# A change to a kernel

A Trainium2 kernel in Tile. Each change is traced through the code before it is run; then its result is given, and at the end why.

## The inputs

From the reference program:

~~~python
D_MODEL = 1024
BATCH = 1
SEQ = 256
DEPTH = 2
HEAD_DIM = 64
GROUP_W = D_MODEL // 4
MIX_W = 4 * GROUP_W
DIFF_HEADS = GROUP_W // HEAD_DIM
DIFF_QK_DIM = HEAD_DIM // 2
CONV_W = GROUP_W
CONV_KERNEL = 31
GMLP_HEADS = GROUP_W // HEAD_DIM
GMLP_W = GROUP_W
CHUNK = 128
FOX_HEADS = GROUP_W // HEAD_DIM
FOX_W = GROUP_W
D_FF = ((8 * D_MODEL // 3 + 127) // 128) * 128
Q_BLOCK = 128
N_MOD = 9
EPS = 1e-6
NEG_INF = -1e30
DIFF_Q0 = 0
DIFF_K0 = DIFF_Q0 + DIFF_HEADS * 2 * DIFF_QK_DIM
DIFF_V0 = DIFF_K0 + DIFF_HEADS * 2 * DIFF_QK_DIM
CONV0 = DIFF_V0 + DIFF_HEADS * HEAD_DIM
GMLP0 = CONV0 + 2 * CONV_W
FOX_Q0 = GMLP0 + 2 * GMLP_W
FOX_K0 = FOX_Q0 + FOX_W
FOX_V0 = FOX_K0 + FOX_W
FOX_F0 = FOX_V0 + FOX_W
IN_COLS = FOX_F0 + FOX_HEADS
DIL_GROUPS = ((128, 1), (512, 4), (2048, 16))
HEADS_PER_DIL_GROUP = 4
N_HEADS_A = HEADS_PER_DIL_GROUP * len(DIL_GROUPS)
N_HEADS_B = 6
N_HEADS_C = 6
N_HEADS = N_HEADS_A + N_HEADS_B + N_HEADS_C
MIX_WIDTH = N_HEADS * HEAD_DIM
def setup_inputs(seed=0):
    out = dict(first_inputs(seed))
    for name, value in second_inputs(seed + 1).items():
        if name != "x":
            out[name + "_2"] = value
    return out
def setup_inputs(seed=0):
    import zlib
    import numpy as np
    out = dict(_drawn_inputs(seed))
    spreads = {}
    factors = {'diff_qk_g': 7.763,
     'diff_out_g': 5.028,
     'conv_b': 7.022,
     'conv_norm_g': 5.49,
     'conv_norm_b': 8.0,
     'gmlp_norm_g': 8.0,
     'gmlp_norm_b': 8.0,
     'gmlp_bs': 3.074,
     'fox_qk_g': 8.0}
    for name, (base, spread) in spreads.items():
        noise = np.random.default_rng([zlib.crc32(name.encode()), seed]).standard_normal(out[name].shape)
        drawn = base * np.exp(spread * noise) if base else spread * noise
        out[name] = jnp.asarray(drawn.astype(out[name].dtype))
    for name, factor in factors.items():
        out[name] = (out[name] * factor).astype(out[name].dtype)
    return out
~~~

## The kernel

This version passes the check below. Parts that the changes do not touch are left out, as marked.

~~~python
import math
from contextlib import ExitStack
import concourse.bass as bass
from concourse import mybir
from concourse._compat import with_exitstack
F = mybir.dt.float32
R = mybir.dt.float32r
AF = mybir.ActivationFunctionType
OP = mybir.AluOpType
AX = mybir.AxisListType
P = 128
D = 1024
S = 256
L = 2
DFF = 2816
DFF2 = 4096
NFB = DFF // 256
KT = D // P
NEG = -1e30
EPS = 1e-6
FFN_BLOCKS = [[(256 * b, 256), (DFF + 256 * b, 256)] for b in range(NFB)]
MIX_BLOCKS = [[(768, 512)], [(2304, 260)], [(1792, 512)], [(0, 512)], [(1280, 512)], [(512, 256)]]
MIX_OUT = [3, 2, 1, 0]
GROUPS = [2, 0, 1]
QKV_BLOCKS = [[(1536 * t + 512 * g, 512)] for g in GROUPS for t in range(3)]
GATE_BLOCKS = [[(4608 + 512 * i, 512)] for i in range(6)]
UP_BLOCKS = [[(512 * b, 512)] for b in range(8)]
ADA_ORDER = [v for i in range(3) for v in (3 * i + 1, 3 * i, 3 * i + 2)]
def width(block):
    return sum(n for _, n in block)
def in_sizes(blocks):
    return [2 * width(b) for b in blocks for _ in range(4)]
def out_sizes(k):
    return [1024] * (k // P)
def packed(sizes):
    at, where = 0, {}
    for name, n in sizes:
        where[name] = (at, n)
        at += n
    return where, at
COLS, NCOLS = packed([
    ("c", 8), ("norm_g", 48), ("ada_b", 144), ("norm_mix_2", 16), ("norm_mlp_2", 16), ("diff_qk_g", 4),
    ("diff_out_g", 2), ("conv_w", 124), ("conv_b", 4), ("conv_norm_g", 4), ("conv_norm_b", 4), ("gmlp_bs", 8),
    ("fox_qk_g", 4), ("fox_fb", 8), ("diff_lambda", 256)])
CON, NCON = packed([
    ("ident", 128), ("ones", 128), ("causal", 256), ("dil", 768), ("strict", 384), ("tail", 128), ("head", 128),
    ("cos", 32), ("sin", 32), ("pair", 128)])
TABLES = {
    AF.Exp: "natural_log_exp_and_others", AF.Ln: "natural_log_exp_and_others", AF.Silu: "silu_and_others",
    AF.Sigmoid: "sigmoid_and_others", AF.Gelu_apprx_tanh: "gelu_apprx_tanh_and_others",
}
class Plan:
    def __init__(self):
        self.clock = dict(pe=0.0, act=0.0, dve=0.0, pool=0.0, dma=0.0)
        self.written, self.read, self.mark, self.count = {}, {}, 0.0, 0
    @property
    def now(self):
        return self.clock["pe"]
    @staticmethod
    def box(ap):
        pitch = ap.ap[0][0]
        p, a = divmod(ap.offset, pitch)
        return p, p + ap.ap[0][1], a, a + 1 + sum(s * (n - 1) for s, n in ap.ap[1:])
    @staticmethod
    def meet(a, b):
        return a[0] < b[1] and b[0] < a[1] and a[2] < b[3] and b[2] < a[3]
    def stamps(self, table, ap):
        box = self.box(ap)
        return [stamp for b, stamp in table.get(ap.name, ()) if self.meet(box, b)]
    def put(self, table, ap, stamp):
        box = self.box(ap)
        kept = [e for e in table.get(ap.name, ()) if not (box[0] <= e[0][0] and e[0][1] <= box[1] and box[2] <= e[0][2] and e[0][3] <= box[3]
                                                         and (table is self.written or e[1][1] == stamp[1]))]
        table[ap.name] = kept + [(box, stamp)]
    def wrote(self, ap, t, eng):
        self.put(self.written, ap, (t, eng))
    def ready(self, ap):
        return max([t for t, _ in self.stamps(self.written, ap)], default=0.0) + 0.1
    def after(self, eng, stamp):
        t, by = stamp
        if by == eng:
            return t + (0.13 if eng == "dve" else 0.0)
        return t + (0.06 if eng == "pe" else 0.2 if by == "pe" else 0.14)
    def note(self, eng, cost, outs, ins):
        self.count += 1
        t = self.clock[eng]
        for a in ins + outs:
            for stamp in self.stamps(self.written, a):
                t = max(t, self.after(eng, stamp))
        for a in outs:
            for stamp in self.stamps(self.read, a):
                t = max(t, self.after(eng, stamp))
        t += cost
        self.clock[eng] = t
        for a in ins:
            self.put(self.read, a, (t, eng))
        for a in outs:
            self.wrote(a, t, eng)
        if eng != "pe":
            self.mark = max(self.mark, t + 0.1)
class Engine:
    def __init__(self, plan, key, eng):
        self.plan, self.key, self.eng, self.table = plan, key, eng, None
    def cost(self, op, out, ins, kw):
        n = 1
        for x in out.shape[1:]:
            n *= x
        n = n / 1000
        if self.key == "pe":
            if op == "transpose":
                return 0.11
            if ins[0].dtype == R:
                return 0.4219 * n
            return max(1.675 * n, 0.218)
        if self.key == "act":
            aps = sum(isinstance(kw.get(x), bass.AP) for x in ("scale", "bias", "accum_out"))
            return 0.05 + 0.88 * n + 0.093 * aps
        if self.key == "pool":
            return 0.47 if op == "tensor_tensor" else 0.16 if n < 0.1 else 0.1 + 3.0 * n
        if op == "reciprocal":
            return 0.07 + 6.4 * n
        if op == "scalar_tensor_tensor":
            return 0.13 + 1.04 * n
        if op == "bn_stats":
            return 0.34
        if op == "tensor_reduce":
            return 0.07 + 1.04 * ins[0].shape[1] * (ins[0].shape[2] if len(ins[0].shape) > 2 else 1) / 1000
        if op in ("tensor_scalar", "tensor_copy"):
            return 0.13 + (1.04 if str(ins[0].space) == bass.MemoryType.PSUM else 0.52) * n
        return 0.07 + 1.04 * n
    def __getattr__(self, op):
        fn = getattr(self.eng, op)
        def call(*args, **kw):
            if self.key == "act" and op == "activation":
                table = TABLES.get(args[2])
                if table not in (None, self.table):
                    self.eng.preload_act_table_set(table)
                    self.table = table
                    self.plan.note("act", 1.28, [], [])
            aps = [a for a in list(args) + list(kw.values()) if isinstance(a, bass.AP)]
            out = aps[0]
            outs = [out] + ([kw["accum_out"]] if isinstance(kw.get("accum_out"), bass.AP) else [])
            ins = [a for a in aps[1:] if a is not kw.get("accum_out")]
            self.plan.note(self.key, self.cost(op, out, ins, kw), outs, ins)
            return fn(*args, **kw)
        return call
class Ring:
    def __init__(self, pool, tag, n):
        self.pool, self.tag, self.n, self.free, self.count = pool, tag, n, n, 0
    def take(self, shape, dt=F):
        assert self.free > 0, self.tag
        self.free -= 1
        self.count += 1
        return self.pool.tile(shape, dt, name=f"{self.tag}{self.count}", tag=self.tag, bufs=self.n)
    def put(self, n=1):
        self.free += n
        assert self.free <= self.n, self.tag
    def has(self, n):
        return self.free >= n
class Background:
    def __init__(self, plan, width):
        self.plan, self.urgent, self.rest, self.width = plan, [], [], width
    def add(self, gen, urgent=False, due=0.0):
        e = [gen, due, self.urgent if urgent else self.rest]
        e[2].append(e)
        return e
    def step(self, e):
        self.plan.mark, n = 0.0, self.plan.count
        try:
            next(e[0])
            e[1] = max(e[1], self.plan.mark)
        except StopIteration:
            e[2].remove(e)
            e[2] = None
            return True
        return self.plan.count > n
    def tick(self):
        n = 0
        for e in self.urgent + self.rest[: self.width]:
            if e[2] is not None and e[1] <= self.plan.now:
                n += self.step(e)
        return n
    def idle(self):
        due = [e[1] for e in self.urgent + self.rest[: self.width] if e[1] > self.plan.now]
        self.plan.clock["pe"] = min(due + [self.plan.now + 0.2])
@with_exitstack
def two_blocks(ctx: ExitStack, tc, w, out, dbg=None, stages=99):
    nc = tc.nc
    pool = ctx.enter_context(tc.tile_pool(name="sb", bufs=1))
    psum = ctx.enter_context(tc.tile_pool(name="ps", bufs=1, space=bass.MemoryType.PSUM))
    ctx.enter_context(tc.manual_schedule())
    NRAW, NBASE, NMOST, NARENA, SPARE = 8, 18, 16, 40, 6
    SKEW = 8
    TAPS = 4
    APART = 3
    EARLY = 4
    FIRST = [1, 2, 4, 6, 8]
    WHOLE = (3, 5)
    plan = Plan()
    pe, ve, sc_, gp = (Engine(plan, k, e) for k, e in (("pe", nc.tensor), ("dve", nc.vector), ("act", nc.scalar), ("pool", nc.gpsimd)))
    arena = Ring(pool, "c4", NARENA)
    evr = Ring(pool, "ev", 4)
    smr = Ring(pool, "sm", 8)
    dlr = Ring(pool, "dl", 2)
    psr = Ring(psum, "bank", 8)
    bg = Background(plan, 4)
    serial = [0]
    def name(x):
        serial[0] += 1
        return f"{x}{serial[0]}"
    def stat(n=1):
        return pool.tile([P, 16], F, name=name("st"), tag="st", bufs=32)[:, :n]
    mine = dict(held=0, quota=3)
    def aux_free(n=1):
        return psr.free - max(0, mine["quota"] - mine["held"]) >= n
    def aux(shape=(P, 512)):
        return psr.take(list(shape))
    def room(n=1):
        return arena.free - max(0, NBASE - st["held"]) >= n
    def until(cond):
        while not cond():
            yield
    def ripe(*aps):
        return until(lambda: all(plan.ready(a) <= plan.now + 0.1 for a in aps))
    def wait(cond, what):
        n = 0
        while not cond():
            pump()
            if not bg.tick():
                bg.idle()
            flush()
            n += 1
            assert n < 20000, (what, st, arena.free, psr.free, mine, smr.free, dlr.free, evr.free, describe())
    def describe():
        o = []
        for e in bg.urgent + bg.rest:
            g, names = e[0], []
            while g is not None and hasattr(g, "gi_frame") and g.gi_frame:
                names.append((g.__name__, g.gi_frame.f_lineno))
                g = g.gi_yieldfrom
            o.append(names)
        return o
    def drain(entries):
        n = 0
        while True:
            left = [e for e in entries if e[2] is not None]
            if not left:
                return
            pump()
            moved = bg.tick()
            for e in left:
                if e[2] is bg.rest and e not in bg.rest[: bg.width] and e[1] <= plan.now:
                    moved += bg.step(e)
            if not moved:
                bg.idle()
            flush()
            n += 1
            assert n < 20000, (st, plan.clock, arena.free, psr.free, mine, smr.free, dlr.free, evr.free, describe(), [e[1] for e in bg.urgent + bg.rest])
    units = []
    def add(nm, l, sizes, whole=lambda i: False):
        at = 0
        for i, n in enumerate(sizes):
            units.append((w[nm][l, at * P:(at + n) * P].rearrange("(p n) -> p n", p=P), n, "whole" if whole(i) else None))
            at += n
    parts = []
    for l in range(L):
        for i in range(3):
            at = len(units)
            if i == 1:
                add("w_in", l, in_sizes(MIX_BLOCKS), lambda i: i // 4 in WHOLE)
                add("w_out", l, out_sizes(D), lambda i: True)
            else:
                add(f"ffn{i // 2 + 1}_w_in", l, in_sizes(FFN_BLOCKS))
                add(f"ffn{i // 2 + 1}_w_out", l, out_sizes(DFF))
            parts.append(units[at:])
    units.clear()
    for l in range(L):
        at = len(units)
        add("w_in_2", l, in_sizes(QKV_BLOCKS + GATE_BLOCKS))
        in_, units[at:] = units[at:], []
        units += in_[:4 * len(QKV_BLOCKS)]
        for i, (nm, k) in enumerate((("w_out_a_2", 256), ("w_out_b_2", 384), ("w_out_c_2", 384))):
            units += in_[4 * len(QKV_BLOCKS) + 8 * i:][:8]
            add(nm, l, out_sizes(k))
        add("w_o_2", l, out_sizes(D))
        add("w_up_2", l, in_sizes(UP_BLOCKS))
        add("w_down_2", l, out_sizes(DFF2))
    def modulation(l, *vs):
        return [(w["ada_w"][l, at * P:(at + 1024) * P].rearrange("(p n) -> p n", p=P), 1024, (l, v, k))
                for v in vs for k in range(KT) for at in [(v * KT + k) * 1024]]
    stream = []
    among = {0: (modulation(0, 2, 4, 3, 5, 7, 6), 0, 50), 2: (modulation(0, 8) + modulation(1, 1, 0, 2), 10, 60),
             3: (modulation(1, 4, 3, 5, 7, 6), 8, 60), 5: (modulation(1, 8), 12, 56)}
    for part, us in enumerate(parts):
        if part == 0:
            sc0, sh0 = modulation(0, 1), modulation(0, 0)
            for c in range(4):
                stream += [u for k in (2 * c, 2 * c + 1) for u in (sc0[k], sh0[k])] + [us[4 * b + c] for b in range(EARLY)]
            us = us[4 * EARLY:]
        extra, a, b = among.get(part, ([], 0, 1))
        k = 0
        for i, u in enumerate(us):
            while k < len(extra) and k < (i - a) * len(extra) / (b - a):
                stream.append(extra[k])
                k += 1
            stream.append(u)
        stream += extra[k:]
    stream += units
    st = dict(fetch=0, conv=0, raws=0, held=0, made=0, released=0, want=0, hurry=0)
    raw_of, chunks = {}, []
    def spare(n=1):
        return arena.free >= n and (st["held"] + n <= NBASE or arena.free >= n + SPARE)
    def fetch():
        while st["fetch"] < len(stream) and st["raws"] < NRAW and spare():
            ap, n = stream[st["fetch"]][:2]
            t = arena.take([P, 1024])
            nc.sync.dma_start(t[:, :n], ap)
            begin = max(plan.clock["dma"], plan.now)
            plan.clock["dma"] = begin + n * 1.42e-3
            plan.wrote(t, plan.clock["dma"] + 2.0, "dma")
            raw_of[st["fetch"]] = t
            st["fetch"] += 1
            st["raws"] += 1
            st["held"] += 1
    def next_raw():
        del raw_of[st["conv"]]
        st["conv"] += 1
        st["raws"] -= 1
    def pump(force=False, most=None, goal=None):
        while True:
            fetch()
            i = st["conv"]
            if i >= st["fetch"] or i == most or st["made"] == goal:
                return
            ap, n, what = stream[i]
            raw = raw_of[i]
            ahead = st["made"] - st["want"]
            if not force and (st["made"] < 4 * EARLY or plan.ready(raw) > plan.now + 0.3):
                return
            if what == "whole":
                chunks.append((raw, None))
                st["made"] += 1
                next_raw()
                continue
            if what is not None:
                if not ada_unit(raw, *what):
                    return
                arena.put()
                st["held"] -= 1
                next_raw()
                continue
            if st["made"] - st["released"] >= NMOST or not (spare(2) or (force and ahead <= 0 and arena.free >= 2)):
                return
            if not force and st["hurry"] and ahead >= 4:
                return
            late = max(plan.clock["act"], plan.clock["dve"]) - plan.now
            if not force and late > (0.5 if ahead >= 5 else 2.0 if ahead >= 3 else 4.0):
                return
            hi, lo = arena.take([P, 1024], R), arena.take([P, 1024], R)
            st["held"] += 1
            arena.put()
            sc_.copy(hi[:, :n], raw[:, :n])
            ve.tensor_tensor(lo[:, :n], raw[:, :n], hi[:, :n].bitcast(F), op=OP.subtract)
            chunks.append((hi, lo))
            st["made"] += 1
            next_raw()
    def chunk():
        i = st["want"]
        n = 0
        while len(chunks) <= i:
            pump(True, goal=min(i + 2, 4 * EARLY) if EARLY <= i < 4 * EARLY else i + 1 if i < EARLY else None)
            if len(chunks) <= i and not bg.tick():
                bg.idle()
            flush()
            n += 1
            assert n < 20000, (st, arena.free, describe())
        st["want"] += 1
        c = chunks[i]
        chunks[i] = None
        return c
    back = []
    def release(c):
        back.append(1 if c[1] is None else 2)
    def flush():
        for n in back:
            st["released"] += 1
            st["held"] -= n
            arena.put(n)
        back.clear()
    def tick():
        pump()
        bg.tick()
        flush()
    h = []
    col = pool.tile([P, NCOLS], F, name="col")
    nc.scalar.dma_start(col, w["cols"])
    for tt in range(2):
        h.append(pool.tile([P, D], F, name=f"h{tt}"))
    con = pool.tile([P, NCON], F, name="con")
    small = pool.tile([P, 2], F, name="small")
    gp.memset(small[:, 0:1], EPS)
    gp.memset(small[:, 1:2], -0.5)
    C = lambda nm, a=0, n=None: con[:, CON[nm][0] + a:CON[nm][0] + (a + n if n else CON[nm][1])]
    K = lambda nm, a=0, n=None: col[:, COLS[nm][0] + a:COLS[nm][0] + (a + n if n else COLS[nm][1])]
    ident, ones, eps = C("ident"), C("ones"), small[:, 0:1]
    ones_r = pool.tile([P, P], R, name="ones_r")
    cond = pool.tile([P, KT], F, name="cond")
    cond_row = pool.tile([P, D], F, name="cond_row")
    gains = pool.tile([P, 16], F, name="gains")
    ws = pool.tile([P, 4, P], F, name="ws")
    def layer_setup(l):
        g = gains[:, 8 * l:8 * l + 8]
        li = 0.8 - 0.6 * math.exp(-0.3 * l)
        ve.tensor_scalar(g[:, 0:1], K("diff_qk_g", 2 * l, 1), 32 ** -0.5, None, op0=OP.mult)
        ve.tensor_scalar(g[:, 1:2], K("diff_out_g", l, 1), 1.0 - li, None, op0=OP.mult)
        ve.tensor_scalar(g[:, 2:3], K("fox_qk_g", 2 * l, 1), 1.0, None, op0=OP.mult)
        ve.tensor_scalar(g[:64, 2:3], K("fox_qk_g", 2 * l, 1)[:64], 64 ** -0.5, None, op0=OP.mult)
        lv = K("diff_lambda", 128 * l, 128)
        pr, e = stat(2), stat(2)
        yield from until(lambda: evr.has(1))
        tmp = evr.take([P, 512])
        for j in range(2):
            ve.tensor_tensor(tmp[:, 32 * j:32 * j + 32], lv[:, 64 * j:64 * j + 32], lv[:, 64 * j + 32:64 * j + 64], op=OP.mult)
        ve.tensor_reduce(pr, tmp[:, :64].rearrange("p (a b) -> p a b", b=32), axis=AX.X, op=OP.add)
        evr.put()
        sc_.activation(e, pr, AF.Exp)
        ve.tensor_tensor(g[:, 3:4], e[:, 1:2], e[:, 0:1], op=OP.subtract)
        ve.tensor_scalar(g[:, 3:4], g[:, 3:4], li, None, op0=OP.subtract)
    def rpow(src, scale):
        n = src.shape[-1]
        a, b = stat(n), stat(n)
        sc_.activation(a, src, AF.Ln, scale=scale, bias=eps)
        sc_.activation(b, a, AF.Exp, scale=-0.5)
        return b
    def rpow_pool(src, scale):
        a, b = stat(1), stat(1)
        gp.tensor_scalar(a, src, scale, EPS, op0=OP.mult, op1=OP.add)
        gp.tensor_tensor(b, a, small[:, 1:2], op=OP.pow)
        return b
    ada_acc, mod_val, mod_there = {}, {}, {}
    def ada_unit(raw, l, v, kt):
        key = (l, v)
        if v % 3 != 2:
            t = mod_tile(l, v)
            ve.tensor_tensor_reduce(raw, raw, cond_row, scale=1.0, scalar=K("ada_b", 72 * l + 8 * v + kt, 1), op0=OP.mult, op1=OP.add,
                                    accum_out=t[:, kt:kt + 1])
            if kt + 1 in (FIRST if key in ((0, 0), (0, 1)) else [KT]):
                a = slice(mod_there[key], kt + 1)
                if v % 3 == 1:
                    ve.scalar_tensor_tensor(t[:, a], t[:, a], 1.0, K("norm_g", 24 * l + 8 * (v // 3) + a.start, a.stop - a.start),
                                            op0=OP.add, op1=OP.mult)
                mod_there[key] = a.stop
            return True
        if key not in ada_acc:
            if not room(3):
                return False
            ada_acc[key] = arena.take([P, D]), arena.take([P, D])
            br = ada_acc[key][1]
            nc.sync.dma_start(br[0:1], w["ada_b"][l:l + 1, v * D:(v + 1) * D])
            plan.wrote(br, plan.now + 3.0, "dma")
        acc, br = ada_acc[key]
        c = cond[:, kt:kt + 1]
        if kt == 0:
            ve.tensor_scalar(acc, raw, c, None, op0=OP.mult)
        else:
            ve.scalar_tensor_tensor(acc, raw, c, acc, op0=OP.mult, op1=OP.add)
        if kt == KT - 1:
            ve.tensor_tensor(acc[0:1], acc[0:1], br[0:1], op=OP.add)
            arena.put()
            bg.add(ada_reduce(l, v, acc), urgent=True, due=plan.ready(acc) + 2.0)
        return True
    def mod_tile(l, v):
        if (l, v) not in mod_val:
            mod_val[l, v], mod_there[l, v] = pool.tile([P, KT], F, name=f"mod{l}_{v}"), 0
        return mod_val[l, v]
    def ada_reduce(l, v, acc):
        yield from until(lambda: room(3))
        g, hi, lo = arena.take([P, D]), arena.take([P, D], R), arena.take([P, D], R)
        split(acc, hi, lo)
        arena.put()
        yield
        for hf in range(2):
            yield from until(aux_free)
            ps, s = aux(), slice(512 * hf, 512 * hf + 512)
            pe.matmul(ps, ones_r, hi[:, s], start=True, stop=False)
            pe.matmul(ps, ones_r, lo[:, s], start=False, stop=True)
            sc_.activation(g[:, s], ps, AF.Copy, scale=1.0 if v // 3 == 1 else 0.5)
            psr.put()
        arena.put(2)
        yield
        mod_val[(l, v)] = g
    class Normed:
        def __init__(self, mods=None, gain=None, keep=False, first=False):
            self.mods, self.gain, self.keep, self.first = mods, gain, keep, first
            self.e, self.xT, self.rs, self.x, self.ss = ([None, None] for _ in range(5))
            self.squares, self.halves, self.there = [0, 0], [0, 0], [[], []]
        def begin(self, tt):
            self.halves[tt] = 1
            if self.mods:
                self.square(tt)
            else:
                self.go(tt)
        def start(self, tt):
            first, self.halves[tt] = self.halves[tt] == 0, 2
            if self.mods or first:
                self.go(tt)
        def go(self, tt):
            self.e[tt] = bg.add(self.chain(tt), urgent=True, due=plan.now)
            bg.step(self.e[tt])
        def square(self, tt):
            hf = self.squares[tt]
            self.squares[tt] += 1
            if hf == 0:
                self.ss[tt] = stat(3)
            j = pool.tile([P, 512], F, name=name("junk"), tag="junk", bufs=1)
            sc_.activation(j, h[tt][:, 512 * hf:512 * hf + 512], AF.Square, accum_out=self.ss[tt][:, hf:hf + 1])
        def stats(self, tt):
            while self.squares[tt] < 2:
                self.square(tt)
            ss = self.ss[tt]
            ve.tensor_tensor(ss[:, 2:3], ss[:, 0:1], ss[:, 1:2], op=OP.add)
            self.rs[tt] = rpow_pool(ss[:, 2:3], 1.0 / D)
# ... lines 523 to 546 left out
        def finish(self, tt, k):
            wait(lambda: self.there[tt] and self.there[tt][-1] > k, "rows")
        def free(self):
            arena.put(6 if self.keep else 4)
    class Final(Normed):
        def __init__(self):
            Normed.__init__(self)
            self.g = None
        def begin(self, tt):
            if tt == 0:
                wait(room, "gains")
                self.g = arena.take([P, D])
                nc.scalar.dma_start(self.g, w["norm_final_2"][None, :].to_broadcast([P, D]))
            self.square(tt)
            self.gained(tt, 0)
        def gained(self, tt, hf):
            s = slice(512 * hf, 512 * hf + 512)
            ve.tensor_tensor(h[tt][:, s], h[tt][:, s], self.g[:, s], op=OP.mult)
        def start(self, tt):
            self.square(tt)
            self.gained(tt, 1)
            self.stats(tt)
            for hf in range(2):
                s = slice(512 * hf, 512 * hf + 512)
                if hf:
                    ve.tensor_scalar(h[tt][:, s], h[tt][:, s], self.rs[tt], None, op0=OP.mult)
                else:
                    sc_.activation(h[tt][:, s], h[tt][:, s], AF.Copy, scale=self.rs[tt])
                (nc.sync, nc.scalar)[hf].dma_start(out[tt * P:tt * P + P, s], h[tt][:, s])
    def to_xT(src, A, dst, mods=None, whole=None, there=None, have=lambda hf: True):
        hi, lo = dst
        banks = []
        def turn():
            hf = len(banks)
            yield from until(lambda: have(hf))
            yield from ripe(src[:, 512 * hf:512 * hf + 512])
            yield from until(aux_free)
            banks.append(aux((P, 4, P)))
            for j in range(4):
                k = 4 * hf + j
                pe.transpose(banks[-1][:, j], src[:, P * k:P * k + P], ident)
        yield from turn()
        B = None
        if mods:
# ... lines 591 to 593 left out
            A, B = mods[1]()
# ... lines 595 to 619 left out
    def first_xT(src, dst, mods, there):
# ... lines 621 to 633 left out
        for a in (slice(a, b) for a, b in zip([0] + FIRST, FIRST)):
            made = 0 if a.stop == 1 else 1 if a.stop == 2 else EARLY * (a.start // 2) + 2
            yield from until(lambda: mods[0](a.stop) and st["made"] >= made)
            A, B = mods[1]()
# ... lines 638 to 643 left out
    def split(src, hi, lo):
        sc_.copy(hi, src)
        ve.tensor_tensor(lo, src, hi.bitcast(F), op=OP.subtract)
    upcoming = []
    def rows_ready(tt, hf=1):
        if hf == 0:
            upcoming[0].begin(tt)
            return
        upcoming[0].start(tt)
        if tt == 1:
            upcoming.pop(0)
    def gemm_in(n_, blocks, evac):
        whole, nb = range(4), len(blocks)
        if st["want"] == 0:
            order = [(b, tt, whole[c:c + 1]) for c in whole for b in range(EARLY) for tt in range(2)]
            order += [(b, tt, whole) for b in range(EARLY, nb) for tt in range(2)]
            mine["quota"] = 8
        else:
# ... lines 662 to 697 left out
    def done_bank():
        psr.put()
        mine["held"] -= 1
    def gemm_out(nk, lhs, evac, skew, used=lambda k: None):
# ... lines 702 to 729 left out
        held = []
        apart = min(skew, APART)
        for tt in range(2):
            for i in range(skew):
# ... lines 734 to 753 left out
        def __init__(self, nk):
            self.t, self.nk, self.pend = {}, nk, {}
        def room(self, k):
            return k // 4 in self.t or room(2)
        def at(self, k):
            q = k // 4
            if q not in self.t:
                self.t[q] = (arena.take([P, 4, S], R), arena.take([P, 4, S], R))
            return self.t[q]
        def lhs(self, k, tt):
            drain(self.pend.pop(k, []))
            return tuple(t[:, k % 4, tt * P:tt * P + P] for t in self.t[k // 4])
        def used(self, k):
            if k % 4 == 3 or k == self.nk - 1:
                arena.put(2)
    def swiglu(n_, residual):
# ... lines 770 to 788 left out
        def evac(b, tt, ps):
            wait(lambda: evr.has(2), "ev")
            s, x = evr.take([P, 256]), evr.take([P, 256])
            sc_.activation(s, ps[:, :256], AF.Silu)
            ve.tensor_tensor(x, s, ps[:, 256:], op=OP.mult)
            done_bank()
            evr.put()
            hid.pend.setdefault(2 * b, []).append(bg.add(turn(b, tt, x), urgent=True, due=plan.ready(x)))
        gemm_in(n_, FFN_BLOCKS, evac)
        n_.free()
        gemm_out(2 * NFB, hid.lhs, residual, SKEW, hid.used)
    def residual_gated(key):
        def evac(tt, hf, ps):
            wait(lambda: key in mod_val and evr.has(1), "gate")
            t = evr.take([P, 512])
            hs = h[tt][:, 512 * hf:512 * hf + 512]
            ve.tensor_tensor(t, ps, mod_val[key][:, 512 * hf:512 * hf + 512], op=OP.mult)
            done_bank()
            ve.tensor_tensor(hs, hs, t, op=OP.add)
            evr.put()
            if tt == 1 and hf == 1:
                arena.put()
            rows_ready(tt, hf)
        return evac
    def residual_plain(tt, hf, ps):
        hs = h[tt][:, 512 * hf:512 * hf + 512]
        ve.tensor_tensor(hs, hs, ps, op=OP.add)
        done_bank()
        rows_ready(tt, hf)
    def dump(i):
        if dbg is not None:
            for tt in range(2):
                nc.sync.dma_start(dbg[i, tt * P:(tt + 1) * P], h[tt])
    def masked(dst, ps, mask, m, init=3e38):
        ve.tensor_tensor_reduce(dst, ps, mask, scale=-1.0, scalar=init, op0=OP.add, op1=OP.min, accum_out=m)
    def expo(x, m):
        l_ = stat(1)
        sc_.activation(x, x, AF.Exp, scale=-1.0, bias=m, accum_out=l_)
        return l_
# ... lines 828 to 857 left out
    def evac_copy(dst, src):
        if plan.clock["act"] < plan.clock["dve"]:
            sc_.copy(dst, src)
        else:
            ve.tensor_copy(dst, src)
    def transpose_p(tiles):
        for sm in tiles:
            yield from until(aux_free)
            bank = aux()
            for x in range(3):
                pe.transpose(bank[:, x * P:x * P + P], sm[:, x * P:x * P + P], ident)
            evac_copy(sm, bank[:, :384])
            psr.put()
        yield
    def times_v(o, vs, pts, first=True, last=True):
        for t, a, b in ((0, slice(0, S), slice(0, S)), (1, slice(P, S), slice(S, S + P))):
            for i in range(2):
                pe.matmul(o[64 * i:64 * i + 64, a], vs[i](t), pts[i][:, b], start=first and t == 0, stop=last and t == 1)
# ... lines 876 to 894 left out
    def mixing(l, n_, residual):
# ... lines 896 to 898 left out
        T = {"gates": 0}
        def o_dst(kt, n=1):
            t, k = oT[kt // 4], kt % 4
            return t[:, k] if n == 1 else t[:, k:k + n]
# ... lines 903 to 906 left out
        def conv_in(tt, ps):
# ... lines 908 to 913 left out
            def turn():
# ... lines 915 to 927 left out
                if T["in"] == 2:
                    yield
                    yield from conv()
            bgs["conv"].append(bg.add(turn(), urgent=True, due=plan.ready(y)))
        def conv():
            yield from until(lambda: room(1))
# ... lines 934 to 969 left out
        def layer_norm(src, dst):
            bs, mv = stat(6), stat(2)
            ve.bn_stats(bs, src)
            ve.bn_aggr(mv, bs)
            yield
            r = rpow(mv[:, 1:2], 1.0)
            yield
            ve.tensor_scalar(dst, src, mv[:, 0:1], r, op0=OP.subtract, op1=OP.mult)
        def qk_norm(ps, n, d, dst):
            yield from until(lambda: evr.has(1))
            q = evr.take([P, n * d])
            s = stat(n)
            sc_.activation(q, ps, AF.Square)
            ve.tensor_reduce(s, q.rearrange("p (n d) -> p n d", d=d), axis=AX.X, op=OP.add)
            evr.put()
            yield
            r = rpow(s, 1.0 / d)
            yield
            ve.tensor_tensor(dst, ps.rearrange("p (n d) -> p n d", d=d), r[:, :, None].to_broadcast([P, n, d]), op=OP.mult)
# ... lines 989 to 1013 left out
        def diff_v(tt, ps):
            if tt == 0:
                wait(lambda: room(1), "arena")
                T["dv"] = arena.take([P, 2, 256])
            sc_.copy(T["dv"][:, tt], ps[:, :256])
            done_bank()
            T[f"dv{tt}"] = True
# ... lines 1021 to 1054 left out
        def fox_v(tt, ps):
            if tt == 0:
                wait(lambda: room(1), "arena")
                T["fv"] = arena.take([P, 2, 256])
                T["fl"] = pool.tile([P, 2, 4], F, name=f"fl{l}")
# ... lines 1060 to 1065 left out
            sc_.activation(a, a, AF.Ln, bias=1.0)
            ve.scalar_tensor_tensor(T["fl"][:, tt], x, 0.0, a, op0=OP.min, op1=OP.subtract)
        def fox_qk(tt, ps):
            def turn():
# ... lines 1070 to 1102 left out
        def fox_pair(p):
            yield from until(lambda: T["fturn", 0][2] is None and T["fturn", 1][2] is None)
            yield from causal_pair([2 * p, 2 * p + 1], lambda i: T["fq"][0:65, i], lambda i: T["fk"][0:65, i],
                                   lambda i, t: T["fv"][:, t, 64 * i:64 * i + 64], o_dst(6 + p))
            T["fleft"] -= 1
            if T["fleft"] == 0:
                arena.put(3)
        def gmlp(tt, ps):
            if tt == 0:
                wait(lambda: room(1), "arena")
                T["uv"] = arena.take([P, 2, 512])
            sc_.activation(T["uv"][:, tt], ps, AF.Gelu_apprx_tanh)
            done_bank()
            if tt == 1:
                bgs["gmlp"].append(bg.add(spatial(), urgent=True, due=plan.ready(T["uv"])))
        def spatial():
            uv = T["uv"]
# ... lines 1120 to 1148 left out
        def evac(b, tt, ps):
            if b == 2 and tt == 0:
                ve.tensor_tensor(ws, ws, C("head")[:, None, :].to_broadcast([P, 4, P]), op=OP.mult)
            todo[b](tt, ps)
# ... lines 1153 to 1156 left out
        def lhs(k, tt):
            kt = order[k]
            if k % 2 == 0:
                drain(bgs[names[kt // 2]])
            return o_dst(kt)[:, tt * P:tt * P + P]
        gemm_out(8, lhs, residual, 4)
        arena.put(2)
    def second_layer(l, n_, n_mlp):
# ... lines 1165 to 1168 left out
        def head(t, i):
            return t[i // 8][64 * (i % 2):64 * (i % 2) + 64, (i % 8) // 2]
        def value(i, t):
            return V[i // 8][:, t, 64 * (i % 8):64 * (i % 8) + 64]
        def free_group(g):
            left[g] -= 1
            if left[g] == 0:
                arena.put(3)
        def qkv(b, tt, ps):
# ... lines 1178 to 1200 left out
            def turn():
                yield from until(aux_free)
                bank = aux((P, 4, P))
                for j in range(4):
                    pe.transpose(bank[:, j], z[:, 2 * j:2 * j + 2].rearrange("p n d -> p (n d)"), ident)
                evr.put()
                a = slice(tt * P, tt * P + P)
                if what == 0:
                    sc_.mul(dst[g][:, :, a], bank, 0.125)
                else:
                    evac_copy(dst[g][:, :, a], bank)
                psr.put()
            turns[g, what, tt] = bg.add(turn(), urgent=True, due=plan.ready(z))
        def transposed(g):
            return until(lambda: all(turns[g, i, tt][2] is None for i in range(2) for tt in range(2)))
        def out_tiles(br):
            if br not in oT:
                yield from until(lambda: room(2))
                if br not in oT:
                    oT[br] = arena.take([P, 3, S], R), arena.take([P, 3, S], R)
        def pair(g, i, br, p):
            yield from transposed(g)
            yield from out_tiles(br)
            yield from causal_pair([i, i + 1], lambda i: head(qT, i), lambda i: head(kT, i), value,
                                   (oT[br][0][:, p], oT[br][1][:, p]))
            free_group(g)
        def ready(g):
            if g == 1:
                for p in range(2):
                    done["a"].append(bg.add(dilated_pair(p)))
                    done["b"].append(bg.add(pair(1, 12 + 2 * p, "b", p)))
            if g == 2:
                for p in range(3):
                    done["c"].append(bg.add(stick_pair(p)))
                done["b"].append(bg.add(pair(2, 16, "b", 2)))
# ... lines 1236 to 1303 left out
            yield from until(lambda: aux_free(2))
            banks = [aux(), aux()]
            for u, ps in zip(us, banks):
                pe.matmul(ps[:, :S], C("tail"), u[:, :S], start=True, stop=False)
                pe.matmul(ps[:, P:S], ones, u[:, S:], start=False, stop=True)
                pe.matmul(ps[:, S:384], C("tail"), u[:, S:], start=True, stop=True)
            smr.put(2)
            yield
            for z, ps in zip(zs, banks):
                ve.tensor_tensor(z, z, ps[:, :384], op=OP.subtract)
                psr.put()
                sc_.activation(z, z, AF.Exp)
            yield
            yield from until(aux_free)
            o = aux()
            times_v(o, [lambda t, x=x: value(x, t) for x in heads], zs)
            smr.put(2)
            yield
            split(o[:, :S], oT["c"][0][:, p], oT["c"][1][:, p])
            psr.put()
            free_group(2)
        gates = {}
        def gate(b, tt, ps):
            if tt == 0:
                wait(lambda: room(1), "arena")
                gates[b] = arena.take([P, 2, 512])
            sc_.activation(gates[b][:, tt], ps, AF.Copy, scale=n_.rs[tt])
            done_bank()
        gemm_in(n_, QKV_BLOCKS, qkv)
        wait(lambda: room(2), "arena")
        merged = [arena.take([P, D]) for _ in range(2)]
        mT = [None, None]
        there, halves = [[], []], [0, 0]
        def turn(tt):
            st["hurry"] += 1
            yield from until(lambda: room(2))
            mT[tt] = arena.take([P, KT, P], R), arena.take([P, KT, P], R)
            yield from to_xT(merged[tt], None, mT[tt], there=there[tt], have=lambda hf: halves[tt] > hf)
            arena.put()
            st["hurry"] -= 1
        for bi, br in enumerate("abc"):
            gemm_in(n_, GATE_BLOCKS[2 * bi:2 * bi + 2], lambda b, tt, ps: gate(2 * bi + b, tt, ps))
            if bi == 2:
                n_.free()
            drain(done[br])
            for j in range(2):
                g = gates[2 * bi + j]
                sc_.activation(g, g, AF.Sigmoid)
            def y_evac(tt, hf, ps):
                m = merged[tt][:, 512 * hf:512 * hf + 512]
                if bi == 0:
                    ve.tensor_tensor(m, ps, gates[hf][:, tt], op=OP.mult)
                else:
                    wait(lambda: evr.has(1), "ev")
                    t = evr.take([P, 512])
                    ve.tensor_tensor(t, ps, gates[2 * bi + hf][:, tt], op=OP.mult)
                    ve.tensor_tensor(m, m, t, op=OP.add)
                    evr.put()
                done_bank()
                if bi == 2:
                    halves[tt] += 1
                if bi == 2 and hf == 0:
                    bg.add(turn(tt), urgent=True, due=plan.ready(m))
            nk = 2 if bi == 0 else 3
            gemm_out(nk, lambda k, tt: tuple(t[:, k, tt * P:tt * P + P] for t in oT[br]), y_evac, nk)
            arena.put(4)
        def lhs(k, tt):
            wait(lambda: len(there[tt]) > k // 4, "merged")
            return tuple(t[:, k] for t in mT[tt])
        gemm_out(8, lhs, residual_plain, 8)
        arena.put(4)
        dump(6 + 2 * l)
        if 7 + 2 * l >= stages:
            return False
        mlp(l, n_mlp)
        dump(7 + 2 * l)
        return 8 + 2 * l < stages
    def mlp(l, n_):
        hid = Hidden(32)
        def turn(b, tt, x):
            yield from until(aux_free)
            ps = aux((P, 4, P))
            for j in range(4):
                pe.transpose(ps[:, j], x[:, j * P:j * P + P], ident)
            evr.put()
            yield from until(lambda: hid.room(4 * b))
            hi, lo = hid.at(4 * b)
            a = slice(tt * P, tt * P + P)
            split(ps, hi[:, :, a], lo[:, :, a])
            psr.put()
        def evac(b, tt, ps):
            wait(lambda: evr.has(1), "ev")
            x = evr.take([P, 512])
            sc_.activation(x, ps, AF.Relu, scale=n_.rs[tt])
            done_bank()
            ve.tensor_tensor(x, x, x, op=OP.mult)
            hid.pend.setdefault(4 * b, []).append(bg.add(turn(b, tt, x), urgent=True, due=plan.ready(x)))
        gemm_in(n_, UP_BLOCKS, evac)
        n_.free()
        gemm_out(32, hid.lhs, residual_plain, SKEW, hid.used)
    norms = []
    for l in range(L):
        for i in range(3):
            norms.append(Normed(mods=((l, 3 * i + 1), (l, 3 * i)), keep=i == 1, first=not norms))
    for l in range(L):
        norms.append(Normed(gain=K("norm_mix_2", 8 * l, 8)))
        norms.append(Normed(gain=K("norm_mlp_2", 8 * l, 8)))
    upcoming += norms + [Final()]
    at = CON["causal"][0]
    def rows_in(tt):
        begin = max(plan.clock["dma"], plan.now)
        nc.sync.dma_start(h[tt], w["x"][tt * P:(tt + 1) * P])
        plan.clock["dma"] = begin + 1.45
        plan.wrote(h[tt], plan.clock["dma"] + 2.0, "dma")
        if tt == 0:
            nc.sync.dma_start(con[:, :at], w["const"][:, :at])
            plan.clock["dma"] += 0.4
            plan.wrote(con, plan.clock["dma"] + 2.0, "dma")
        def begins():
            yield from until(lambda: plan.ready(h[tt]) <= plan.now + 1.0)
            rows_ready(tt)
        bg.add(begins(), urgent=True)
    nc.scalar.dma_start(cond_row, w["c"].to_broadcast([P, D]))
    plan.clock["dma"] = 2.5
    plan.wrote(cond_row, 5.0, "dma")
    for tt in range(2):
        rows_in(tt)
    sc_.activation(cond_row, cond_row, AF.Silu)
    sc_.activation(cond, K("c"), AF.Silu)
    def late():
        yield from until(lambda: plan.now > 60.0)
        sc_.copy(ones_r, ones)
        nc.scalar.dma_start(con[:, at:], w["const"][:, at:])
    def begin(cond):
        while not cond():
            if not bg.tick():
                bg.idle()
    begin(lambda: all(len(norms[0].there[tt]) == 2 for tt in range(2)))
    pump(True, 4)
    begin(lambda: all(len(norms[0].there[tt]) == 3 for tt in range(2)))
    setup = [bg.add(late())]
    setup += [bg.add(layer_setup(l), due=60.0) for l in range(L)]
    def program():
        for l in range(L):
            for i in range(3):
                n_ = norms[3 * l + i]
                res = residual_gated((l, 3 * i + 2))
                if i == 1:
                    drain(setup)
                    mixing(l, n_, res)
                else:
                    swiglu(n_, res)
                dump(3 * l + i)
                if 3 * l + i + 1 >= stages:
                    return False
        for l in range(L):
            if not second_layer(l, norms[6 + 2 * l], norms[7 + 2 * l]):
                return False
        return True
    program()
def _lay(inputs):
    import numpy as np
    def lay_in(wt, blocks):
        parts = []
        for block in blocks:
            cols = np.concatenate([wt[:, a:a + n] for a, n in block], 1) if len(block) > 1 else wt[:, block[0][0]:block[0][0] + block[0][1]]
            parts.append(cols.reshape(4, 2, P, -1).transpose(0, 2, 1, 3).reshape(-1))
        return np.concatenate(parts)
    def lay_out(wt):
        return wt.reshape(-1)
    g = {k: np.asarray(v) for k, v in inputs.items()}
    a = {}
    each = lambda name, f: np.stack([f(g[name][l]) for l in range(L)])
    a["x"] = g["x"].reshape(S, D)
    a["c"] = g["c"].reshape(1, D)
    a["ada_w"] = each("ada_w", lambda t: np.concatenate([lay_out(m if v % 3 == 2 else m.T) for v in range(9) for m in [t[:, v * D:(v + 1) * D]]]))
    a["ada_b"] = g["ada_b"]
    for n in ("ffn1", "ffn2"):
        a[n + "_w_in"] = each(n + "_w_in", lambda t: lay_in(t, FFN_BLOCKS))
        a[n + "_w_out"] = each(n + "_w_out", lay_out)
    a["w_in"] = each("w_in", lambda t: lay_in(t, MIX_BLOCKS))
    a["w_out"] = each("w_out", lambda t: lay_out(np.concatenate([t[256 * p:256 * p + 256] for p in MIX_OUT])))
    a["w_in_2"] = each("w_in_2", lambda t: lay_in(t, QKV_BLOCKS + GATE_BLOCKS))
    for n in ("w_out_a_2", "w_out_b_2", "w_out_c_2", "w_o_2", "w_down_2"):
        a[n] = each(n, lay_out)
    a["w_up_2"] = each("w_up_2", lambda t: lay_in(t, UP_BLOCKS))
    a["norm_final_2"] = g["norm_final_2"]
    a["gmlp_ws"] = np.ascontiguousarray(g["gmlp_ws"].transpose(0, 3, 1, 2))
    a["gmlp_rows"] = np.stack([g["gmlp_norm_g"], g["gmlp_norm_b"]], 1)
    f32 = np.float32
    cols = np.zeros((P, NCOLS), f32)
    def put(name, t):
        at, n = COLS[name]
        cols[:, at:at + n] = t.reshape(P, n)
    feat = lambda t: t.reshape(-1, P).T
    put("c", feat(g["c"]))
    for n in ("norm_g", "ada_b", "norm_mix_2", "norm_mlp_2", "conv_b", "conv_norm_g", "conv_norm_b"):
        put(n, feat(g[n]))
    put("diff_qk_g", np.tile(g["diff_qk_g"].reshape(4, 32), (1, 4)).T)
    put("diff_out_g", np.tile(g["diff_out_g"], (1, 2)).T)
    put("conv_w", g["conv_w"].reshape(L, 31, 2, P).transpose(3, 0, 2, 1))
    put("gmlp_bs", g["gmlp_bs"].transpose(2, 0, 1))
    fox = np.ones((P, 4), f32)
    fox[:64] = g["fox_qk_g"].reshape(4, 64).T
    put("fox_qk_g", fox)
    put("fox_fb", np.tile(g["fox_fb"].reshape(1, 8), (P, 1)))
    put("diff_lambda", np.tile(g["diff_lambda"].reshape(1, 256), (P, 1)))
    a["cols"] = cols
    con = np.zeros((P, NCON), f32)
    def const(name, t):
        at, n = CON[name]
        con[:, at:at + n] = t
    i, j = np.arange(P)[:, None], np.arange(P)[None, :]
    no = lambda m: np.where(m, f32(0), f32(NEG))
    tri = no(j <= i)
    const("ident", (i == j))
    const("ones", 1.0)
    const("causal", np.concatenate([np.zeros((P, P), f32), tri], 1))
    dil = [no(j >= i), tri]
    for d in (4, 16):
        dil += [no((i - j) % d == 0), no(((i - j) % d == 0) & (j <= i))]
    const("dil", np.concatenate(dil, 1))
    strict = no(i < j)
    const("strict", np.concatenate([strict, np.zeros((P, P), f32), strict], 1))
    const("tail", (i >= j))
    const("head", (i <= j))
    inv = np.exp(f32(-math.log(500000.0)) * np.arange(0, 16, 2, dtype=f32) / f32(16)).astype(f32)
    ang = (np.arange(S, dtype=f32)[:, None] * inv[None, :]).astype(f32)
    cs, sn = np.cos(ang).astype(f32), np.sin(ang).astype(f32)
    both = lambda p, q: np.concatenate([p, q], 1).reshape(2, P, 16).transpose(1, 0, 2).reshape(P, 32)
    const("cos", both(cs, cs))
    const("sin", both(-sn, sn))
    const("pair", np.where((i // 64) == (j // 64), f32(1 / 64), f32(0)))
    a["const"] = con
    return {k: np.ascontiguousarray(v) for k, v in a.items()}
def kernel(**inputs):
    import concourse.bacc as _bacc
    import concourse.tile as _tile
    from concourse.bass_utils import run_bass_kernel_spmd as _run
    nc = _bacc.Bacc("TRN2", target_bir_lowering=False, num_devices=1, dynamic_dma_scratch_size=1024)
    arrays, args = {}, {}
    for name, a in _lay(inputs).items():
        arrays[f"in_{name}_dram"] = a
        args[name] = nc.dram_tensor(f"in_{name}_dram", a.shape, mybir.dt.from_np(a.dtype), kind="ExternalInput").ap()
    out = nc.dram_tensor("out_0_dram", (S, D), F, kind="ExternalOutput").ap()
    with _tile.TileContext(nc) as tc:
        two_blocks(tc, args, out)
    r = _run(nc, [arrays], core_ids=[0])
    return r.results[0]["out_0_dram"].reshape(1, S, D)
~~~

## The check

Each version is built for the chip and then run in the instruction-level simulator with its race detector on. The run must end, and the outputs must be finite and agree with the reference within bounds. A version can fail by a data race, a semaphore race, a deadlock, NaN or inf, wrong values, a read of memory that it has not written, or a refusal by the build. The simulator fills memory that was never written with NaN and refuses most reads of bytes that still belong to an earlier tile. Tile gives a tile its slot at its first write; tiles of one tag take their slots in the order in which the code first writes them, while other ready work may be reordered; a deadlock over slots is found when the kernel is built.

## Change 1, to the kernel above

~~~diff
--- before.py
+++ after.py
@@ -110,7 +110,7 @@
             if op == "transpose":
                 return 0.11
             if ins[0].dtype == R:
-                return 0.4219 * n
+                return 0.4428 * n
             return max(1.675 * n, 0.218)
         if self.key == "act":
             aps = sum(isinstance(kw.get(x), bass.AP) for x in ("scale", "bias", "accum_out"))
@@ -289,7 +289,7 @@
         return [(w["ada_w"][l, at * P:(at + 1024) * P].rearrange("(p n) -> p n", p=P), 1024, (l, v, k))
                 for v in vs for k in range(KT) for at in [(v * KT + k) * 1024]]
     stream = []
-    among = {0: (modulation(0, 2, 4, 3, 5, 7, 6), 0, 50), 2: (modulation(0, 8) + modulation(1, 1, 0, 2), 10, 60),
+    among = {0: (modulation(0, 2, 4, 3, 5, 7, 6), 4, 50), 2: (modulation(0, 8) + modulation(1, 1, 0, 2), 10, 60),
              3: (modulation(1, 4, 3, 5, 7, 6), 8, 60), 5: (modulation(1, 8), 12, 56)}
     for part, us in enumerate(parts):
         if part == 0:
@@ -368,7 +368,7 @@
         i = st["want"]
         n = 0
         while len(chunks) <= i:
-            pump(True, goal=min(i + 2, 4 * EARLY) if EARLY <= i < 4 * EARLY else i + 1 if i < EARLY else None)
+            pump(True, goal=i + 3 if 3 * EARLY <= i < 4 * EARLY else i + 2 if EARLY <= i < 3 * EARLY else i + 1 if i < EARLY else None)
             if len(chunks) <= i and not bg.tick():
                 bg.idle()
             flush()
@@ -1431,7 +1431,7 @@
     sc_.activation(cond_row, cond_row, AF.Silu)
     sc_.activation(cond, K("c"), AF.Silu)
     def late():
-        yield from until(lambda: plan.now > 60.0)
+        yield from until(lambda: plan.now > 70.0)
         sc_.copy(ones_r, ones)
         nc.scalar.dma_start(con[:, at:], w["const"][:, at:])
     def begin(cond):
@@ -1442,7 +1442,7 @@
     pump(True, 4)
     begin(lambda: all(len(norms[0].there[tt]) == 3 for tt in range(2)))
     setup = [bg.add(late())]
-    setup += [bg.add(layer_setup(l), due=60.0) for l in range(L)]
+    setup += [bg.add(layer_setup(l), due=150.0) for l in range(L)]
     def program():
         for l in range(L):
             for i in range(3):
~~~

### Trace

1. The hunks, in order:
- `Engine.cost`: an R matmul costs `0.4428 * n` in the plan instead of `0.4219 * n`. It touches no operand, only `plan.clock`.
- `among[0]`: start `a` goes 0 -> 4, so stream order changes.
- `chunk()`: the `goal` for i = 12..15 becomes i + 3. It touches `c4` tiles (`hi`, `lo`).
- `late()`: threshold 60 -> 70. It writes `ones_r` and `con[:, at:]`.
- `layer_setup`: due 60 -> 150. It writes `gains`, and uses tags `st` and `ev`.

2. Cost. The value reaches only `note`, which moves clocks and stamps. They choose when a generator is stepped or a unit converted. Could a resource be taken without being free? `Ring.take` asserts `self.free > 0`, and the printed takers come after `room`, `spare`, `aux_free`, `evr.has` or, for a forced conversion, `arena.free >= 2`. The emission order may shift. A late bank or slot is still awaited by count, and Tile makes the semaphores from the emitted order. Nothing printed relies on a real time.

3. Stream. Part 0 holds 44 + 22 = 66 weight units. `us[16:]` leaves 50, with 48 modulation units. At a = 4 the test is `k < (i-4)*48/46`. For i = 0..4 nothing is inserted. At i = 5 one is. At i = 12 the bound is 8.35, so k = 7 is in. At i = 49 the bound is 46.96, so 47 are placed and extra[47] is left. `stream += extra[k:]` appends it: (0,6), kt 7. Is a unit lost or duplicated? No. It is still ahead of part 1 and belongs to the third norm. The (0,2) gate is awaited by `key in mod_val`. Order inside (l, v) remains kt 0..7, so `acc` is written at kt = 0 before it is accumulated.

4. Goals. `made` equals `len(chunks)`, and `pump` is called with a goal only when `len(chunks) <= i`. So made <= i is below the goal, and the equality test `st["made"] == goal` cannot be jumped over. Trips: i = 0..3 make one each. i = 4 makes up to 6, i = 6 up to 8, i = 8 up to 10, i = 10 up to 12. i = 12 makes up to 15 (formerly 14). i = 15 makes up to 18.

5. `first_xT` needs `made >= EARLY*(a.start//2)+2`: 6, 10, 14 for starts 2, 4, 6. The counts reached at i = 4, 8, 12 are 6, 10, 15. Does any trip supply less than before? For i = 4..11 the goal equals the old one; at i = 12 it is larger. The modulation columns for k = 6, 7 precede chunk 12 in the stream, so `mods[0](8)` can be met.

6. Making 18 at i = 15 reaches the weights at i = 0, 1 of the remainder. By step 3 no modulation unit lies between. If space is short, `spare(2)` fails with ahead > 0 and `pump` returns. Then `len(chunks) > i` already, so `chunk` goes on. For the needed chunk, `ahead <= 0 and arena.free >= 2` still admits it. `gemm_in`'s release lines are left out, but the count held is bounded by the same tests. No new cycle shows.

7. `ones_r`. The readers are the matmuls in `ada_reduce`, in `pe.matmul(ps, ones_r, ...)`. Can one be emitted before `sc_.copy(ones_r, ones)`? The DMA clock after rows is about 2.5 + 1.45 + 0.4 + 1.45 = 5.8. The last (0,2) unit has 32 + 13 + 7 units before it. Its end is about 5.8 + 53*1.454 = 83, ready at 85. Even a forced conversion has `note` raise the DVE clock to the raw's stamp. So `due=plan.ready(acc)+2.0` is about 87, above 70.

8. `tick` steps urgent entries first. Could a jump of `plan.now` from below 70 past 87 let the matmul go first? The first step of `ada_reduce` only splits and yields. `late` is first in `rest` with due 0. Its idle steps leave `mark` at 0, so it runs in that same tick. The matmul comes at a later tick. `ones` is column 128..255, inside `con[:, :at]` with at = 256, loaded in `rows_in`. This closes with margin.

9. `con[:, at:]` and `gains`. The printed readers are in mixing and the second model. `drain(setup)` stands ahead of `mixing`, and returns only when all three entries are finished. If now is below 150, `idle` advances the clock by up to 0.2 a pass, at most several hundred passes against 20000. Part 0's traffic (about 130 units at 1.45) ends near 190 anyway.

10. `layer_setup` at 150 competes with `swiglu` for `ev`. It takes one after `evr.has(1)` and returns it in the same step, with no yield between. `pr` and `e` are first written after that wait and are read at once, with no yield between, so they hold their `st` slots only within that step, and a cycle over the 32 is unlikely. The Exp set is tracked by `self.table`, so the next Silu reloads its own.

11. Weighing: no fault found. The riskiest access is the read of `ones_r` after the later `late()`. It closes by `due=plan.ready(acc)+2.0` together with the yield after `split`. The remaining risk is the shifted interleaving through unprinted generators. The forecast is that the version passes.

Verdict before the run: it passes the check (chance of passing: 93 in 100).

### Result

The version passed the check. It also gave the right result on a Trainium2 chip.

## Why change 1 passed

A near version read memory that it had not written, or went out of bounds:

~~~text
RuntimeError: Attempt to read data for sbuf tensor ones_r_71 (id: 11) accessed memory that's uninitialized
~~~

From that version to this one:

~~~diff
--- before.py
+++ after.py
@@ -1432,5 +1432,5 @@
     sc_.activation(cond, K("c"), AF.Silu)
     def late():
-        yield from until(lambda: plan.now > 150.0)
+        yield from until(lambda: plan.now > 70.0)
         sc_.copy(ones_r, ones)
         nc.scalar.dma_start(con[:, at:], w["const"][:, at:])
~~~

The place most likely to break is `ones_r`. Its only printed writer is `sc_.copy(ones_r, ones)` in `late()`, and the printed matmuls that read it are in `ada_reduce`. The rule comes from the code: the writer must be emitted before the first reader, since Tile orders what it is given and cannot supply a missing earlier write. Nothing links the two except plan time.

The last unit of key (0, 2) is the 51st in the stream: 32 early ones, 11 weights and 7 modulation units precede it. Its planned DMA end is at least about 5.8 + 51 * 1.454 = 80, its stamp about 82, and `due=plan.ready(acc) + 2.0` about 84. `late()` becomes eligible above 70. Even after a jump past both times, the first working step of `ada_reduce` splits and yields, and `late()`, first in `rest`, runs in that same tick.

In the near version `late()` waited for `plan.now > 150.0`, so a reduction due before that could be emitted first. The message names `ones_r_71` as uninitialized, and the only differing line is that threshold. Which matmul read it is not named; likely the first (0, 2) reduction. The same version as here also gave the right result on the chip.

The trace in hindsight. Steps 7 and 8 decided it: due time against threshold, then the yield and the place of `late` in `rest`.

Step 3 is false in "At i = 5 one is": the bound is 48/46 = 1.04, so k = 0 and k = 1 both go in. Step 7 is false in "32 + 13 + 7 units before it": extra[7] enters at i = 11 (bound 7.30), so 32 + 11 + 7 = 50 precede it, and by that step's sum the due time comes to about 84, not 87. The margin over 70 stays.

Step 6 does not weigh the `NMOST` test, which admits the needed chunk 15. The pass settles the doubt about interleaving through the left-out generators for this build only.

To carry over. When a deferred one-time write is moved to a later plan time, compute the earliest planned time of each reader that has no explicit wait on it, and check which of the two is emitted first even if the clock jumps past both.
